# Two-layer modulated trunk with spatial-gating, attention and state-space mixers and an MLP

A Trainium2 kernel in Tile, and a series of changes to it. Each change is traced through the code, then its result is given.

The kernel keeps 256 prompt and 128 sample columns of `x` in SBUF and runs two layers of `mixers` and `mlp` over them. Weights arrive as 4 KiB-per-partition units through `raw`, are split into F32R `whi` and `wlo`, and the PE sums three products per block into PSUM banks of the tags `acc`, `mx` and `yy`. Modulation columns `mod` are made by `ada`, whose pairs are spread over the start block, over every sixth weight unit (`flow`) and over the calls of `entry` (`gap`). In `mixers`, the generator `chores` carries the spatial mix, attention and state-space work and is advanced by one step at each `side()`, between the weight products. Semaphores come from the tracked reads and writes of each tile, and a slot returns to its tag when every read and write of its tile is done.

## The inputs

The reference program's inputs, by name, type and shape:

~~~text
x_prompt: float32 [1, 256, 1024]
x_sample: float32 [8, 16, 1024]
c_prompt: float32 [1, 1024]
c_sample: float32 [8, 1024]
cache_attn_k: float32 [2, 8, 128, 2, 64]
cache_attn_v: float32 [2, 8, 128, 2, 64]
state_ssm: float32 [2, 8, 16, 64, 128]
state_conv: float32 [2, 8, 3, 1536]
w_ada: float32 [2, 1024, 6144]
b_ada: float32 [2, 6144]
g_mix: float32 [2, 1024]
w_in: float32 [2, 1024, 7440]
sinks: float32 [2, 8]
conv_w: float32 [2, 4, 1536]
conv_b: float32 [2, 1536]
dt_bias: float32 [2, 16]
a_log: float32 [2, 16]
d_skip: float32 [2, 16]
ssm_norm_w: float32 [2, 1024]
gm_ln_g: float32 [2, 512]
gm_ln_b: float32 [2, 512]
gm_w_s: float32 [2, 4, 128, 128]
gm_b_s: float32 [2, 4, 128]
w_attn_o: float32 [2, 512, 1024]
w_ssm_o: float32 [2, 1024, 1024]
w_gm_o: float32 [2, 512, 1024]
w_out: float32 [2, 1024, 1024]
g_ff: float32 [2, 1024]
w_ff1: float32 [2, 1024, 4096]
w_ff2: float32 [2, 4096, 1024]
g_final: float32 [1024]
~~~

## The kernel

This version passes the check below. Parts that the changes do not touch are left out, as marked.

~~~python
import math
from contextlib import ExitStack
import numpy as np
import concourse.bass as bass
import concourse.tile as tile
from concourse import mybir
from concourse._compat import with_exitstack
F32 = mybir.dt.float32
F32R = mybir.dt.float32r
AF = mybir.ActivationFunctionType
ALU = mybir.AluOpType
AX = mybir.AxisListType
L = 2
D = 1024
T = 384
NP = 256
KD = 8
U = 1024
UKV = 544
EPS = 1e-6
GC = math.sqrt(2.0 / math.pi)
NEG = -1e30
AHEAD = 1000
SPARE = (6, 6)
FIRST = 2
def _layout(*fields):
    at, out = 0, {}
    for name, width in fields:
        out[name] = (at, width)
        at += width
    return out, at
SM, SMW = _layout(
    ("b_ada", 48), ("g_mix", 8), ("g_ff", 8), ("ssm_w", 8), ("conv_w", 48), ("conv_b", 12),
    ("dskip", 8), ("sink_s", 2), ("dt_bias", 16), ("a_log", 16), ("sinks", 8),
)
CN, CNW = _layout(
# ... lines 37 to 39 left out
GM, GMW = _layout(("ln_g", 512), ("ln_b", 512), ("bs", 512), ("wp", 512), ("ws", 512))
GROUPS, NU = _layout(
    ("gu", 4), ("gv", 4), ("q", 4), ("xbc", 12), ("gm", 12), ("attn", 12), ("z", 8), ("ssm", 16), ("out", 8), ("ff1", 32), ("ff2", 32),
)
XBC = [0, 1, 2, 3, 8, 10, 4, 5, 6, 7, 9, 11]
ADA = [(k, 8 + k) for k in range(8)] + [(k, k + 1) for k in range(16, 24, 2)] + [(24 + k, 32 + k) for k in range(8)] + [(k, k + 1) for k in range(40, 48, 2)]
@with_exitstack
def trunk_kernel(ctx, tc, x_in, c_in, w_ada, sm_in, gf_in, cn_in, wst, wkv, gmc, kc_in, vc_in, hs_in, cs_in,
                 y_out, kp_out, vp_out, sp_out, ks_out, vs_out, ss_out, co_out, gv_out):
    nc = tc.nc
    pe, act, dve, pool, sp = nc.tensor, nc.scalar, nc.vector, nc.gpsimd, nc.sync
    cpool = ctx.enter_context(tc.tile_pool(name="cpool", bufs=1))
    wpool = ctx.enter_context(tc.tile_pool(name="wpool", bufs=1))
    pspool = ctx.enter_context(tc.tile_pool(name="pspool", bufs=1, space=bass.MemoryType.PSUM))
    ids = [0]
    def nm(s):
        ids[0] += 1
        return f"{s}{ids[0]}"
    def psum(tag, bufs):
        return pspool.tile([128, 512], F32, tag=tag, name=nm(tag), bufs=bufs)
    def acc():
        return psum("acc", 3)
    def mx():
        return psum("mx", 3)
    def yi():
        return psum("yi", 1)
    def yy():
        return psum("yy", 1)
    def mm(out, lhsT, rhs, start, stop):
        pe.matmul(out, lhsT, rhs, start=start, stop=stop, skip_group_check=True)
    def one(shape, name):
        return cpool.tile(list(shape), F32, name=name)
    cT = one([128, KD, 32], "cT")
    sc = one([128, KD, 32], "sc")
    cn = one([128, CNW], "cn")
    sm = one([128, L, SMW], "sm")
    gfin = one([128, KD], "gfin")
    x = one([128, KD, T], "x")
    ones = one([128, 128], "ones")
    s1r = cpool.tile([128, 128], F32R, name="s1r")
    eps1 = one([128, 1], "eps1")
    eps4 = one([128, 1], "eps4")
    cpad = one([128, 2, 128], "cpad")
    sp.dma_start(out=cT, in_=c_in)
    for k in range(0, KD, 2):
        sp.dma_start(out=x[:, k:k + 2, :], in_=x_in[:, k:k + 2, :])
    sp.dma_start(out=cn, in_=cn_in)
    sp.dma_start(out=sm, in_=sm_in)
    pool.memset(ones, 1.0)
    pool.memset(eps1, EPS)
    pool.memset(eps4, 4.0 * EPS)
    pool.memset(cpad, 0.0)
    def const(name):
        o, w = CN[name]
        return cn[:, o:o + w]
    ident, t1, t1s, s1, s1s, sel = (const(n) for n in ("ident", "t1", "t1s", "s1", "s1s", "sel"))
    cos, sin = (const(n).rearrange("p (i d) -> p i d", i=3) for n in ("cos", "sin"))
    def small(l, name):
        o, w = SM[name]
        return sm[:, l, o:o + w]
    def transpose(out, in_):
        pe.transpose(out, in_, ident)
    def raw_tile():
        return wpool.tile([128, U], F32, tag="raw", name=nm("raw"), bufs=6)
    def hot():
        return tc.high_priority(offset=AHEAD)
    def split(raw, n, place=None, bufs=3):
        hi = (place or wpool).tile([128, U], F32R, tag="whi", name=nm("whi"), bufs=bufs)
        lo = (place or wpool).tile([128, U], F32R, tag="wlo", name=nm("wlo"), bufs=bufs)
        with hot():
            act.copy(hi[:, :n], raw[:, :n])
            dve.tensor_tensor(lo[:, :n], raw[:, :n], hi[:, :n].bitcast(F32), ALU.subtract)
        return hi[:, :n], lo[:, :n]
    class Stream:
        def __init__(self, l):
            self.l, self.at, self.n, self.ready = l, {}, 0, []
        def unit(self, group, *place):
            if self.ready:
                return self.ready.pop(0)
            n = self.at.get(group, 0)
            self.at[group] = n + 1
            self.n += 1
            if self.n > 8 and self.n % SPARE[self.l] == 0:
                spare(flow[self.l], 1)
            r = raw_tile()
            sp.dma_start(out=r[:, :U], in_=wst[self.l, GROUPS[group][0] + n])
            return split(r, U, *place)
        def fetch(self, group):
            self.ready.append(self.unit(group))
    def f_block(out, w, acts, k0, nk, nk_all):
        whi, wlo = w
        for k in range(nk):
            a, b = whi[:, k * 128:(k + 1) * 128], wlo[:, k * 128:(k + 1) * 128]
            hi, lo = acts[k0 + k]
            mm(out, a, hi, k0 + k == 0, False)
            mm(out, a, lo, False, False)
            mm(out, b, hi, False, k0 + k == nk_all - 1)
    def f_blocks(outs, ws, acts):
        for k in range(KD):
            f_chunk(outs, ws, acts, k)
    def f_chunk(outs, ws, acts, k):
        c = slice(k * 128, (k + 1) * 128)
        hi, lo = acts[k]
        for out, (whi, wlo) in zip(outs, ws):
            mm(out, whi[:, c], hi, k == 0, False)
            mm(out, wlo[:, c], hi, False, False)
        for out, (whi, wlo) in zip(outs, ws):
            mm(out, whi[:, c], lo, False, k == KD - 1)
    def t_group(outs, units, n, kper, acts):
        k = 0
        for whi, wlo in units:
            for kk in range(kper):
                a, b = whi[:, kk * n:(kk + 1) * n], wlo[:, kk * n:(kk + 1) * n]
                hi, lo = acts[k]
                for i in range(3):
                    c = slice(i * 128, (i + 1) * 128)
                    mm(outs[i][:, :n], hi[:, c], a, k == 0, False)
                    mm(outs[i][:, :n], lo[:, c], a, False, False)
                    mm(outs[i][:, :n], hi[:, c], b, False, k == KD - 1)
                k += 1
    def bc(ap, shape, axis):
        return ap.unsqueeze(axis).to_broadcast(list(shape))
    def bt(ap):
        return bc(ap, (128, 8, 16), 2)
    def smp(ap):
        return ap.rearrange("p (b t) -> p b t", b=8)
    def to_hl(hi, lo, t):
        act.copy(hi, t)
        dve.tensor_tensor(lo, t, hi.bitcast(F32), ALU.subtract)
    mod = {}
    def ada(l, a, b, raws=raw_tile, bank=acc):
        if l not in mod:
            mod[l] = cpool.tile([128, 48, 9], F32, tag="mod", name=nm("mod"), bufs=2)
        p = bank()
        for u in range(2):
            r = raws()
            sp.dma_start(out=r[:, :U], in_=w_ada[l, ADA.index((a, b)), u])
            for k in range(4):
                mm(p[32 * k:32 * k + 32, 0:256], sc[:, 4 * u + k, :], r[:, k * 256:(k + 1) * 256], u == 0, u == 1)
        def finish():
            s = ck()[:, 0:256]
            dve.tensor_copy(s, p[:, 0:256])
            for j in range(2):
                transpose(p[:, 256 + j * 128:384 + j * 128], s[:, j * 128:(j + 1) * 128])
            t = wpool.tile([128, 2, 9], F32, tag="adat", name=nm("adat"), bufs=2)
            dve.tensor_reduce(t, p[:, 256:512].rearrange("p (c k n) -> p c n k", c=2, k=4)[:, :, 0:9], AX.X, ALU.add)
            for j, c in enumerate((a, b)):
                pool.tensor_scalar(mod[l][:, c, :], t[:, j], small(l, "b_ada")[:, c:c + 1], None, ALU.add)
        return finish
    flow, gap = [[], []], []
    for l in range(L):
        early = ADA[:8] if l else []
        flow[0] += [(l, *p) for p in early]
        flow[l] += [(l, *p) for p in (ADA[8:22] if not l else ADA[11:20])]
    flow[0] = [p for p in flow[0] if p[0] == 0] + [p for p in flow[0] if p[0] == 1]
    gap += [(0, *p) for p in ADA[22:24]] + [(1, *p) for p in ADA[8:11]] + [(1, *p) for p in ADA[20:24]]
    def spare(queue, n):
        for p in queue[:n]:
            ada(*p)()
        del queue[:n]
    def ck():
        return wpool.tile([128, T], F32, tag="ck", name=nm("ck"), bufs=4)
    class Norm:
        def __init__(self):
            self.n, self.parts = 0, []
        def add(self, ap, last_tanh=True):
            t = wpool.tile([128, T], F32, tag="sqa", name=nm("sqa"), bufs=1) if self.n == 0 else ck()
            if self.n < KD - 1:
                act.activation(t, ap, AF.Square)
            else:
                act.activation(t[:, :NP], ap[:, :NP], AF.Square)
                pool.tensor_tensor(t[:, NP:], ap[:, NP:], ap[:, NP:], ALU.mult)
            self.n += 1
            if self.n == 6 and last_tanh:
                act.activation(wpool.tile([128, 1], F32, tag="root", name=nm("root"), bufs=1), t[:, 0:1], AF.Sqrt)
            if 1 < self.n < KD:
                dve.tensor_tensor(self.parts[0], self.parts[0], t, ALU.add)
            else:
                self.parts.append(t)
        def rstd(self, eps):
            p = mx()
            v, r = p[:, 400:403], p[:, :T]
            for j, a in enumerate(self.parts):
                for i in range(3):
                    mm(v[:, i:i + 1], a[:, i * 128:(i + 1) * 128], ones[:, 0:1], j + i == 0, j + i == 3)
            d = wpool.tile([128, 3], F32, tag="sd", name=nm("sd"), bufs=2)
            act.activation(d, v, AF.Sqrt, bias=eps, scale=1.0 / D)
            dve.reciprocal(d, d)
            g = ck()
            for i in range(3):
                c = slice(i * 128, (i + 1) * 128)
                if i == 1:
                    act.mul(g[:, c], ident, d[:, i:i + 1])
                else:
                    dve.tensor_scalar(g[:, c], ident, d[:, i:i + 1], None, ALU.mult)
                mm(r[:, c], ones, g[:, c], True, True)
            return r
    def hchunks():
        return [
            (wpool.tile([128, T], F32R, tag="hhi", name=nm("hhi"), bufs=KD),
             wpool.tile([128, T], F32R, tag="hlo", name=nm("hlo"), bufs=KD))
            for _ in range(KD)
        ]
    def modulated(l, k, rstd, which, gname, out):
        hi, lo = out
        c = which * 24 + k
        shift, scale = mod[l][:, c, :], mod[l][:, c + 8, :]
        a = wpool.tile([128, 9], F32, tag="amod", name=nm("amod"), bufs=4)
        dve.tensor_scalar(a, scale, 1.0, small(l, gname)[:, k:k + 1], ALU.add, ALU.mult)
        t = ck()
        dve.tensor_tensor(t, x[:, k, :], rstd, ALU.mult)
        act.activation(t[:, :NP], t[:, :NP], AF.Identity, bias=shift[:, 0:1], scale=a[:, 0:1])
        s = smp(t[:, NP:])
        pool.tensor_tensor(s, s, bt(a[:, 1:9]), ALU.mult)
        pool.tensor_tensor(s, s, bt(shift[:, 1:9]), ALU.add)
        to_hl(hi, lo, t)
    def entry(l, norm, which, gname):
        rstd = norm.rstd(eps1)
        for _ in range(FIRST):
            streams[l].fetch(("gu", "ff1")[which])
        n = (2, 3, 4)[2 * l + which - 1]
        later = [ada(*p) for p in gap[:2]]
        h = hchunks()
        for k in range(KD):
            modulated(l, k, rstd, which, gname, h[k])
            if k == 1:
                for f in later:
                    f()
                del gap[:2]
                spare(gap, n - 2)
        return h
    def residual(p, k, g):
        t = wpool.tile([128, 128], F32, tag="rs", name=nm("rs"), bufs=2)
        dve.tensor_tensor(smp(t), smp(p[:, NP:T]), bt(g[:, k, 1:9]), ALU.mult)
        dve.scalar_tensor_tensor(x[:, k, :NP], p[:, :NP], g[:, k, 0:1], x[:, k, :NP], ALU.mult, ALU.add)
        dve.tensor_tensor(x[:, k, NP:], x[:, k, NP:], t, ALU.add)
    act.activation(sc, cT, AF.Tanh, scale=0.5)
    dve.scalar_tensor_tensor(sc, sc, 1.0, cT, ALU.add, ALU.mult)
    dve.tensor_scalar(sc, sc, 0.5, None, ALU.mult)
    streams = [Stream(l) for l in range(L)]
    with tc.tile_pool(name="start", bufs=1) as start:
        def early():
            return start.tile([128, U], F32, tag="early", name=nm("early"), bufs=16)
        norm = Norm()
        for k in range(KD):
            norm.add(x[:, k, :])
        ada(0, 0, 8, early, mx)()
        rstd = norm.rstd(eps1)
        h0, first, ws = hchunks(), [acc(), acc(), acc(), yy()], []
        for k in range(KD):
            if k:
                ada(0, k, 8 + k, early, mx)()
            modulated(0, k, rstd, 0, "g_mix", h0[k])
            if k > 1 and k < 6:
                ws.append(streams[0].unit("gu", start, 4))
            if k == 5:
                for j in range(k):
                    f_chunk([p[:, :T] for p in first], ws, h0, j)
            if k > 4:
                f_chunk([p[:, :T] for p in first], ws, h0, k)
    sp.dma_start(out=gfin, in_=gf_in)
    dve.tensor_copy(s1r, s1)
    def mixers(l, pa, st, h):
        def tm(dt=F32):
            return pa.tile([128, 512], dt, tag="tm", name=nm("tm"), bufs=14)
        def quad(dt=F32):
            return pa.tile([128, 4, T], dt, tag="quad", name=nm("quad"), bufs=4)
        def wide(shape):
            return pa.tile([128, *shape], F32, tag="wide", name=nm("wide"), bufs=3)
        def tiny(shape):
            return pa.tile([128, *shape], F32, tag="tiny", name=nm("tiny"), bufs=10)
        def single(shape, name, dt=F32):
            return pa.tile([128, *shape], dt, tag=name, name=nm(name), bufs=1)
        cols = [slice(i * 128, (i + 1) * 128) for i in range(3)]
        def gelu2(out, p, n):
            a = tm()[:, :n]
            with hot():
                act.activation(a, p, AF.Square)
                dve.tensor_scalar(a, a, GC * 0.044715, GC, ALU.mult, ALU.add)
                dve.tensor_tensor(a, a, p, ALU.mult)
                act.activation(a, a, AF.Tanh)
                dve.scalar_tensor_tensor(out, a, 1.0, p, ALU.add, ALU.mult)
        u = quad()
        for c0, c1 in ((0, FIRST), (FIRST, 4)):
            ps = [acc() for _ in range(c0, c1)] if l else first[c0:c1]
            if l:
                f_blocks([p[:, :T] for p in ps], [st.unit("gu") for _ in ps], h)
            for c, p in zip(range(c0, c1), ps):
                gelu2(u[:, c], p[:, :T], T)
        outs = [mx() for _ in range(3)]
        t_group(outs, [st.unit("gv") for _ in range(4)], 512, 2, h)
        gml = [tm() for _ in range(5)]
        for n, t in enumerate(gml):
            sp.dma_start(out=t, in_=gmc[l, :, n * 512:(n + 1) * 512])
        lg, lb, gbs, wp, ws = gml
        for w, mk in ((wp, t1), (ws, t1s)):
            wv = w.rearrange("p (g t) -> p g t", g=4)
            pool.tensor_tensor(wv, wv, bc(mk, (128, 4, 128), 1), ALU.mult)
        vg = []
        for i in range(3):
            v = tm()
            gelu2(v, outs[i], 512)
            st6 = tiny((6,))
            mv = tiny((2,))
            dve.bn_stats(st6, v)
            dve.bn_aggr(mv, st6)
            vg.append((v, mv))
        for v, mv in vg:
            act.activation(mv[:, 1:2], mv[:, 1:2], AF.Sqrt, bias=eps4)
            dve.reciprocal(mv[:, 1:2], mv[:, 1:2])
            dve.tensor_scalar(v, v, mv[:, 0:1], mv[:, 1:2], ALU.subtract, ALU.mult)
            pool.tensor_tensor(v, v, lg, ALU.mult)
            pool.tensor_tensor(v, v, lb, ALU.add)
        sp.dma_start(out=gv_out[l], in_=vg[2][0])
        outs = [acc() for _ in range(3)]
        units = []
        for n in range(4):
            r = raw_tile()
            sp.dma_start(out=r[:, :UKV], in_=wkv[l, n])
            units.append(split(r, UKV))
        t_group(outs, units, 272, 2, h)
        kv = single((3, 272), "kv")
        for i in range(3):
            with hot():
                act.copy(kv[:, i, :], outs[i][:, :272])
        dt, dta = single((3, 16), "dt"), single((3, 16), "dta")
        nega, raw, e, z, z2 = tiny((16,)), tiny((3, 16)), tiny((3, 16)), tiny((3, 16)), tiny((3, 16))
        act.activation(nega, small(l, "a_log"), AF.Exp)
        dve.tensor_tensor(raw, kv[:, :, 256:272], bc(small(l, "dt_bias"), (128, 3, 16), 1), ALU.add)
        dve.scalar_tensor_tensor(e, raw, -1.0, raw, ALU.mult, ALU.min)
        act.activation(e, e, AF.Exp)
        dve.tensor_scalar(z, e, 2.0, None, ALU.add)
        dve.reciprocal(z, z)
        dve.tensor_tensor(z, z, e, ALU.mult)
        dve.tensor_tensor(z2, z, z, ALU.mult)
        dve.tensor_scalar(e, z2, 1.0 / 15, None, ALU.mult)
        for n in (13, 11, 9, 7, 5, 3):
            dve.scalar_tensor_tensor(e, e, 1.0 / n, z2, ALU.add, ALU.mult)
        dve.scalar_tensor_tensor(e, e, 1.0, z, ALU.add, ALU.mult)
        dve.tensor_scalar(raw, raw, 0.0, None, ALU.max)
        dve.scalar_tensor_tensor(dt, e, 2.0, raw, ALU.mult, ALU.add)
        dve.scalar_tensor_tensor(dta, dt, -1.0, bc(nega, (128, 3, 16), 1), ALU.mult, ALU.mult)
        dtr = single((2, 3, 16), "dtr", F32R)
        to_hl(dtr[:, 0], dtr[:, 1], dta)
# ... lines 384 to 393 left out
        def rope(src, heads, i):
            v = src.rearrange("p (h d) -> p h d", d=64)
            x1, x2 = v[:, :, 0:8], v[:, :, 8:16]
            c, s = bc(cos[:, i], (128, heads, 8), 1), bc(sin[:, i], (128, heads, 8), 1)
            t = [pa.tile([128, 8, 8], F32, tag="rt", name=nm("rt"), bufs=4) for _ in range(4)]
            for dst, a, b in zip(t, (x1, x2, x2, x1), (c, s, c, s)):
                pool.tensor_tensor(dst[:, :heads], a, b, ALU.mult)
            pool.tensor_tensor(x1, t[0][:, :heads], t[1][:, :heads], ALU.subtract)
            pool.tensor_tensor(x2, t[2][:, :heads], t[3][:, :heads], ALU.add)
# ... lines 403 to 414 left out
        def sums():
            p = mx()
            two = dta[:, 0:2].rearrange("p i h -> p (i h)")
            for o, w, r in ((0, t1, two), (32, t1s, dta[:, 2]), (48, s1, two), (80, s1s, dta[:, 2]), (96, ones, dsel)):
                mm(p[:, o:o + r.shape[1]], w, r, True, True)
            act.activation(ex, p[:, 0:240], AF.Exp)
# ... lines 421 to 423 left out
        def turn_k():
            p = mx()
            for i in range(3):
                transpose(p[:, cols[i]], kv[:, i, 0:128])
            act.copy(kT, p[:, :T])
        def turn_q(i):
            p = mx()
            for g in range(4):
                transpose(p[:, g * 128:(g + 1) * 128], qs[i][:, g * 128:(g + 1) * 128])
            if i < 2:
                act.copy(qT[:, :, cols[i]], p.rearrange("p (g t) -> p g t", g=4))
            else:
                act.copy(qTs.rearrange("p b g q -> p g b q"), p.rearrange("p (g b q) -> p g b q", g=4, b=8))
        ghi, glo = quad(F32R), quad(F32R)
        gm = [(ghi[:, g], glo[:, g]) for g in range(4)]
        def mix(i):
            gb = gbs.rearrange("p (g t) -> p g t", g=4)
            w = ws if i == 2 else wp
            p = mx()
            for g in range(4):
                c = slice(g * 128, (g + 1) * 128)
                mm(p[:, c], vg[i][0][:, c], w[:, c], True, True)
            t = tm()
            tv = t.rearrange("p (g t) -> p g t", g=4)
            if i < 2:
                dve.tensor_tensor(t, p, gbs, ALU.add)
            else:
                dve.tensor_tensor(
                    t.rearrange("p (g b q) -> p g b q", g=4, b=8), p.rearrange("p (g b q) -> p g b q", g=4, b=8),
                    bc(gb[:, :, 0:16], (128, 4, 8, 16), 2), ALU.add)
            dve.scalar_tensor_tensor(tv, u[:, :, cols[i]], 0.5, tv, ALU.mult, ALU.mult)
            to_hl(ghi[:, :, cols[i]], glo[:, :, cols[i]], tv)
# ... lines 456 to 484 left out
        def turn_p(i, ng, es, kh):
            pts = []
            for kt in range(i + 1):
                p = mx()
                for g in range(ng):
                    transpose(p[:, g * 128:(g + 1) * 128], es[kh][:, g, kt * 128:(kt + 1) * 128])
                pt = tm()
                act.copy(pt[:, :ng * 128], p[:, :ng * 128])
                pts.append(pt)
            return pts
        def values(i, ng, po, kh, pts):
            for kt, pt in enumerate(pts):
                mm(po[64 * kh:64 * kh + 64, :ng * 128], kv[:, kt, 128 + 64 * kh:192 + 64 * kh], pt[:, :ng * 128],
                   kt == 0, kt == i)
        def attended(i, g0, ng, po):
            pv = po[:, :ng * 128].rearrange("p (g t) -> p g t", g=ng)
            act.copy(ahi[:, g0:g0 + ng, cols[i]], pv)
            dve.tensor_tensor(alo[:, g0:g0 + ng, cols[i]], pv, ahi[:, g0:g0 + ng, cols[i]].bitcast(F32), ALU.subtract)
        def attn_sample():
            kc, vc = wide((8, 144)), wide((8, 128))
            sp.dma_start(out=kc[:, :, 0:128], in_=kc_in[l])
            sp.dma_start(out=vc, in_=vc_in[l])
            pool.tensor_copy(kc[:, :, 128:144], smp(kT[:, NP:]))
            pcs, pns = [tm() for _ in range(2)], [tm() for _ in range(2)]
            for kh in range(2):
                pool.memset(pns[kh], 0.0)
            for hf in range(2):
                pk = [mx()[:, 0:288].rearrange("p (r k) -> p r k", r=2) for _ in range(2)]
                for kh in range(2):
                    w = slice(64 * kh, 64 * kh + 64)
                    for r in range(2):
                        for b2 in range(2):
                            b = (hf * 2 + r) * 2 + b2
                            mm(pk[kh][64 * b2:64 * b2 + 64, r], qTs[w, b].rearrange("p g q -> p (g q)"), kc[w, b], True, True)
                for kh in range(2):
                    e = tm()[:, 0:288].rearrange("p (r k) -> p r k", r=2)
                    den = softmax_rows(pk[kh], 2, small(l, "sink_s")[:, kh:kh + 1].to_broadcast([128, 2]), e)
                    pc = pcs[kh].rearrange("p (r k) -> p r k", r=4)[:, hf * 2:hf * 2 + 2]
                    pool.tensor_tensor(pc, e[:, :, 0:128], bc(den, (128, 2, 128), 2), ALU.mult)
                    for b2 in range(2):
                        w = slice(64 * b2, 64 * b2 + 64)
                        for r in range(2):
                            pr = hf * 2 + r
                            o = pr * 128 + (2 * pr + b2) * 16
                            dve.tensor_scalar(pns[kh][w, o:o + 16], e[w, r, 128:144], den[w, r:r + 1], None, ALU.mult)
                yield
            po = yi()
            for kh in range(2):
                w = slice(64 * kh, 64 * kh + 64)
                pts = []
                for src in (pns[kh], pcs[kh]):
                    p = mx()
                    for r in range(4):
                        transpose(p[:, r * 128:(r + 1) * 128], src[:, r * 128:(r + 1) * 128])
                    pt = tm()
                    act.copy(pt, p)
                    pts.append(pt)
                yield
                mm(po[w, :], kv[:, 2, 128 + 64 * kh:192 + 64 * kh], pts[0], True, False)
                for b in range(8):
                    c = slice(b * 64, (b + 1) * 64)
                    mm(po[w, c], vc[:, b, w], pts[1][:, c], False, True)
            pv = po.rearrange("p (b g q) -> p g b q", b=8, g=4)
            for g in range(4):
                o = smp(ahi[:, g, NP:])
                act.copy(o, pv[:, g])
                dve.tensor_tensor(smp(alo[:, g, NP:]), pv[:, g], o.bitcast(F32), ALU.subtract)
# ... lines 552 to 559 left out
        def conv(c):
            side()
            p = acc()
            f_block(p[:, :T], st.unit("xbc"), h, 0, KD, KD)
            xp = tm()[:, 0:411]
            xsm = xp[:, 259:411].rearrange("p (b t) -> p b t", b=8)
            pool.memset(xp[:, 0:3], 0.0)
            pool.tensor_copy(xsm[:, :, 0:3], cst[:, c])
            with hot():
                act.copy(xp[:, 3:259], p[:, :NP])
                act.copy(xsm[:, :, 3:19], smp(p[:, NP:T]))
            pool.tensor_copy(cout[:, c, 0, :], xp[:, 256:259])
            pool.tensor_copy(cout[:, c, 1:9, :], xsm[:, :, 16:19])
            y = tm()
            n = slice(0, 408)
            act.activation(y[:, n], xp[:, n], AF.Identity, bias=cb[:, c:c + 1], scale=cw[:, c, 0:1])
            for i in range(1, 4):
                dve.scalar_tensor_tensor(y[:, n], xp[:, i:i + 408], cw[:, c, i:i + 1], y[:, n], ALU.mult, ALU.add)
            act.activation(xp[:, n], y[:, n], AF.Tanh)
            q = pa.tile([128, T], F32, tag="xs" if c < 8 else "bc", name=nm("xs"), bufs=8 if c < 8 else 4)
            dve.scalar_tensor_tensor(q[:, :NP], xp[:, :NP], 1.0, y[:, :NP], ALU.add, ALU.mult)
            ths, ys = (a[:, 259:411].rearrange("p (b t) -> p b t", b=8)[:, :, 0:16] for a in (xp, y))
            dve.scalar_tensor_tensor(smp(q[:, NP:]), ths, 1.0, ys, ALU.add, ALU.mult)
            xs[c] = q
        def heads(ap):
            return ap.rearrange("p (h d) -> p h d", h=8)
        def hb_(ap):
            return bc(ap, (128, 8, 64), 2)
        def ssd(g):
# ... lines 589 to 608 left out
            def scaled(i):
                p = mx()
                for c in range(4):
                    transpose(p[:, c * 128:(c + 1) * 128], xs[4 * g + c][:, cols[i]])
                a, b = tm(), tm()
                dve.tensor_tensor(heads(a), heads(p), hb_(dt[:, i, hs]), ALU.mult)
                pool.tensor_tensor(heads(b), heads(a), hb_(erest[i][:, hs]), ALU.mult)
                xdt.append(a)
                xde.append(b)
# ... lines 618 to 636 left out
            to_hl(xr[0], xr[1], xde[2])
            def decay(hq, i):
                h0 = 8 * g + 4 * hq
                rs = [tm(F32R).rearrange("p (h t) -> p h t", h=4) for _ in range(2)]
                for j, e in enumerate((pool, dve)):
                    e.tensor_tensor(
                        rs[j], bc(t1, (128, 4, 128), 1), bc(dtr[:, j, i, h0:h0 + 4].bitcast(F32), (128, 4, 128), 2), ALU.mult)
                return rs
            def mask(hq, i, rs):
                p = mx()
                for j in range(2):
                    mm(p, s1r, rs[j].rearrange("p h t -> p (h t)"), j == 0, j == 1)
                m = tm().rearrange("p (h t) -> p h t", h=4)
                act.activation(m, p.rearrange("p (h t) -> p h t", h=4), AF.Exp)
                dve.tensor_tensor(m, m, bc(cbm[:, i], (128, 4, 128), 1), ALU.mult)
                return m
            def within(hq, i, m):
                p = yy()
                yb = [p[:, c * 128:(c + 1) * 128] for c in range(2)]
                for c in range(2):
                    for hh in range(2):
                        o = (4 * hq + 2 * c + hh) * 64
                        mm(yb[c][64 * hh:64 * hh + 64], xdt[i][:, o:o + 64], m[:, 2 * c + hh], c == 0, i == 0)
                if i:
                    for c in range(2):
                        o = (2 * hq + c) * 128
                        mm(yb[c], yin[i][:, o:o + 128], ident, False, True)
                for c in range(2):
                    k = 4 * g + 2 * hq + c
                    y = xs[k][:, cols[i]]
                    dve.scalar_tensor_tensor(y, y, small(l, "dskip")[:, k:k + 1], yb[c], ALU.mult, ALU.add)
            py = yi()
            def sample(n, b, hb):
                r = slice(32 * (b // 2), 32 * (b // 2) + 32)
                hn = tm()
                mm(py[r, :], cpad[:, b % 2, r], hb, n < 4, n >= 4)
                bm = pa.tile([128, 2, 128], F32R, tag="bm", name=nm("bm"), bufs=2)
                dve.tensor_scalar(bm, btr.bitcast(F32), sel[:, b:b + 1], None, ALU.mult)
                p = mx()
                mm(p, bm[:, 0], xr[0], True, False)
                mm(p, bm[:, 0], xr[1], False, False)
                mm(p, bm[:, 1], xr[0], False, True)
                pool.tensor_tensor(heads(hn), heads(hb), hb_(decb[:, b, hs]), ALU.mult)
                dve.tensor_tensor(hn, hn, p, ALU.add)
                sp.dma_start(out=ss_out[l, :, b, half], in_=hn)
            def state(b):
                hb = tm()
                sp.dma_start(out=hb, in_=hs_in[l, :, b, half])
                return hb
            todo = [(0, 0), (1, 0), (0, 1), (1, 1), (0, 2), (1, 2)]
            order = (0, 2, 4, 6, 1, 3, 5, 7)
            hb, rs, m = state(order[0]), decay(*todo[0]), None
            yield
            for n, b in enumerate(order):
                if n < 7:
                    nxt = state(order[n + 1])
                if m is not None:
                    within(*todo[n - 1], m)
                    m = None
                if n < 4:
                    m = mask(*todo[n], rs)
                    if n < 3:
                        rs = decay(*todo[n + 1])
                sample(n, b, hb)
                hb = nxt
                yield
            yin[2] = tm()
            dve.tensor_tensor(heads(yin[2]), heads(py), hb_(ecum[2][:, hs]), ALU.mult)
            ms = [mask(*a, decay(*a)) for a in todo[4:]]
            yield
            for a, m in zip(todo[4:], ms):
                within(*a, m)
        def chores():
            sums()
            turn_k()
            mix(0)
            yield
            turn_q(0)
            mix(1)
            yield
            a = (0, 0, 4, 128)
            es = scores(*a)
            turn_q(1)
            mix(2)
            yield
            pts = [turn_p(0, 4, es, kh)for kh in range(2)]
            turn_q(2)
            yield
            po = yi()
            for kh in range(2):
                values(0, 4, po, kh, pts[kh])
            attended(0, 0, 4, po)
            for g0 in (0, 2):
                es = scores(1, g0, 2, 256)
                yield
                po = yi()
                pts = turn_p(1, 2, es, 0)
                yield
                values(1, 2, po, 0, pts)
                pts = turn_p(1, 2, es, 1)
                yield
                values(1, 2, po, 1, pts)
                attended(1, g0, 2, po)
            yield from attn_sample()
            yield from ssd(0)
            yield from ssd(1)
        work = chores()
        def side():
            next(work, None)
        for c in XBC:
            conv(c)
        sp.dma_start(out=co_out[l], in_=cout)
        mgt = [wide((3, T)) for _ in range(3)]
        mg = [mgt[k // 3][:, k % 3] for k in range(KD)]
        def gate(group):
            side()
            p = acc()
            f_block(p[:, :T], st.unit(group), h, 0, KD, KD)
            t = ck()
            with hot():
                act.activation(t, p[:, :T], AF.Tanh, scale=0.5)
            return t
        def half_branch(group, acts, first):
            for n in range(0, KD, 2):
                gs = [gate(group), gate(group)]
                side()
                whi, wlo = st.unit(group)
                for j in range(2):
                    p = acc()
                    f_block(p[:, :T], (whi[:, j * 512:(j + 1) * 512], wlo[:, j * 512:(j + 1) * 512]), acts, 0, 4, 4)
                    o = mg[n + j] if first else gs[j]
                    with hot():
                        dve.scalar_tensor_tensor(o, gs[j], 1.0, p[:, :T], ALU.add, ALU.mult)
                    if not first:
                        pool.tensor_tensor(mg[n + j], mg[n + j], o, ALU.add)
        half_branch("gm", gm, True)
        half_branch("attn", attn, False)
        sq = Norm()
        for c in range(KD):
            side()
            p = acc()
            f_block(p[:, :T], st.unit("z"), h, 0, KD, KD)
            t = ck()
            with hot():
                act.activation(t, p[:, :T], AF.Tanh, scale=0.5)
                dve.scalar_tensor_tensor(t, t, 1.0, p[:, :T], ALU.add, ALU.mult)
            if c == 4:
                for _ in work:
                    pass
            dve.tensor_tensor(xs[c], xs[c], t, ALU.mult)
            sq.add(xs[c], False)
        rstd = sq.rstd(eps4)
        gs = [gate("ssm") for _ in range(2)]
        sh, sl = [quad(F32R), quad(F32R)], [quad(F32R), quad(F32R)]
        ssm = []
        for c in range(KD):
            dve.scalar_tensor_tensor(xs[c], xs[c], small(l, "ssm_w")[:, c:c + 1], rstd, ALU.mult, ALU.mult)
            hi, lo = sh[c // 4][:, c % 4], sl[c // 4][:, c % 4]
            to_hl(hi, lo, xs[c])
            ssm.append((hi, lo))
        m2 = hchunks()
        for n in range(KD):
            g = gs.pop(0)
            p = acc()
            f_block(p[:, :T], st.unit("ssm"), ssm, 0, KD, KD)
            if n < KD - 2:
                gs.append(gate("ssm"))
            with hot():
                dve.scalar_tensor_tensor(g, g, 1.0, p[:, :T], ALU.add, ALU.mult)
            dve.tensor_tensor(mg[n], mg[n], g, ALU.add)
            to_hl(m2[n][0], m2[n][1], mg[n])
        gh = cpool.tile([128, KD, 9], F32, tag="gh", name=nm("gh"), bufs=1)
        dve.tensor_scalar(gh, mod[l][:, 16:24, :], 0.5, None, ALU.mult)
        norm = Norm()
        for n in range(KD):
            p = acc()
            f_block(p[:, :T], st.unit("out"), m2, 0, KD, KD)
            residual(p, n, gh)
            norm.add(x[:, n, :])
        return norm
    def mlp(l, pb, st, h):
        f = []
        ps = [acc() for _ in range(FIRST)]
        f_blocks([p[:, :T] for p in ps], [st.unit("ff1") for _ in ps], h)
        for n in range(32):
            if n < FIRST:
                p = ps[n]
            else:
                p = acc()
                f_block(p[:, :T], st.unit("ff1"), h, 0, KD, KD)
            t = ck()
            act.activation(t, p[:, :T], AF.Relu)
            dve.tensor_tensor(t, t, t, ALU.mult)
            hi = pb.tile([128, T], F32R, tag="fhi", name=nm("fhi"), bufs=32)
            lo = pb.tile([128, T], F32R, tag="flo", name=nm("flo"), bufs=32)
            to_hl(hi, lo, t)
            f.append((hi, lo))
        norm = Norm()
        for n in range(KD):
            p = acc()
            for q in range(4):
                f_block(p[:, :T], st.unit("ff2"), f, q * 8, 8, 32)
            residual(p, n, mod[l][:, 40:48, :])
            norm.add(x[:, n, :])
        return norm
    for l in range(L):
        with tc.tile_pool(name=f"pa{l}", bufs=1, reuse_waits="tile") as pa:
            norm = mixers(l, pa, streams[l], entry(l, norm, 0, "g_mix") if l else h0)
        with tc.tile_pool(name=f"pb{l}", bufs=1, reuse_waits="tile") as pb:
            norm = mlp(l, pb, streams[l], entry(l, norm, 1, "g_ff"))
    rstd = norm.rstd(eps1)
    for k in range(KD):
        dve.scalar_tensor_tensor(x[:, k, :], x[:, k, :], gfin[:, k:k + 1], rstd, ALU.mult, ALU.mult)
        sp.dma_start(out=y_out[:, k, :], in_=x[:, k, :])
def _blocks(w):
    l, k, n = w.shape
    return w.reshape(l, k // 128, 128, n // 128, 128).transpose(0, 3, 2, 1, 4).reshape(l, n // 128, 128, k)
def _rows(w, per):
    l, k, n = w.shape
    return w.reshape(l, k // 128 // per, per, 128, n).transpose(0, 1, 3, 2, 4).reshape(l, k // 128 // per, 128, per * n)
def _pairs(w):
    b = _blocks(w)
    l, n, p, k = b.shape
    return b.reshape(l, n // 2, 2, p, k).transpose(0, 1, 3, 2, 4).reshape(l, n // 2, p, 2 * k)
def _host(i):
# ... lines 862 to 868 left out
    o["c"] = c.reshape(KD, 128, 32).transpose(1, 0, 2)
    wa = ins["w_ada"].reshape(L, 2, 4, 128, 48, 128)
    o["w_ada"] = np.stack([wa[:, :, :, :, list(p)].transpose(0, 1, 3, 2, 4, 5).reshape(L, 2, 128, U) for p in ADA], axis=1)
    def cols(v):
        return v.reshape(L, -1, 128).transpose(0, 2, 1)
    def rep(v):
        return np.broadcast_to(v[:, None, :], (L, 128, v.shape[-1]))
    sinks = ins["sinks"]
    srow = np.arange(128) % 64 // 16
    s = {
        "b_ada": cols(ins["b_ada"]), "g_mix": cols(ins["g_mix"]), "g_ff": cols(ins["g_ff"]), "ssm_w": cols(ins["ssm_norm_w"]),
        "conv_w": ins["conv_w"].reshape(L, 4, 12, 128).transpose(0, 3, 2, 1).reshape(L, 128, 48),
        "conv_b": cols(ins["conv_b"]), "dskip": cols(np.repeat(ins["d_skip"], 64, axis=1)),
# ... lines 882 to 886 left out
    a = np.arange(128)
    same = a[:, None] // 16 == a[None, :] // 16
    le, gt = a[:, None] <= a[None, :], a[:, None] > a[None, :]
    pos = np.stack([a, a + 128, 512 + a % 16], axis=1).astype(f)
    inv = (f(500000.0) ** (-np.arange(8, dtype=f) * f(2.0 / 16))).astype(f)
    ang = (pos[:, :, None] * inv).astype(f).astype(np.float64)
    k = {
        "ident": np.eye(128), "t1": le, "t1s": le & same, "s1": gt, "s1s": gt & same,
        "sel": a[:, None] // 16 == np.arange(8),
        "cos": np.cos(ang).reshape(128, 24), "sin": np.sin(ang).reshape(128, 24),
    }
# ... lines 898 to 905 left out
    def half(g, b):
        out = []
        for n in range(4):
            out += [g[:, 2 * n], g[:, 2 * n + 1], b[:, n]]
        return np.stack(out, axis=1)
# ... lines 911 to 931 left out
_INS = ["x", "c", "w_ada", "sm", "gf", "cn", "wst", "wkv", "gmc", "kc", "vc", "hs", "cs"]
_OUTS = [
# ... lines 934 to 936 left out
def kernel(**inputs):
# ... lines 938 to 942 left out
    for name in _INS:
        a = np.ascontiguousarray(host[name])
        arrays[f"in_{name}_dram"] = a
        args.append(nc.dram_tensor(f"in_{name}_dram", a.shape, F32, kind="ExternalInput").ap())
    for name, shape in _OUTS:
        args.append(nc.dram_tensor(f"out_{name}_dram", shape, F32, kind="ExternalOutput").ap())
# ... lines 949 to 964 left out
~~~

## The check

Each version is built for the chip and then run in the instruction-level simulator with its race detector on. The run must end, and the outputs must be finite and agree with the reference within bounds. A version can fail by a data race (a PSUM bank conflict among them), a semaphore race, a deadlock, NaN or inf, wrong values, a read of memory that it has not written, or a refusal by the build. The simulator fills memory that was never written with NaN and refuses most reads of bytes that still belong to an earlier tile. Tile gives a tile its slot at its first write; tiles of one tag take their slots in the order in which the code first writes them, while other ready work may be reordered; a deadlock over slots is found when the kernel is built.

## Change 1, to the kernel above

~~~diff
--- before.py
+++ after.py
@@ -100,10 +100,10 @@
     def transpose(out, in_):
         pe.transpose(out, in_, ident)
     def raw_tile():
-        return wpool.tile([128, U], F32, tag="raw", name=nm("raw"), bufs=6)
+        return wpool.tile([128, U], F32, tag="raw", name=nm("raw"), bufs=4)
     def hot():
         return tc.high_priority(offset=AHEAD)
-    def split(raw, n, place=None, bufs=3):
+    def split(raw, n, place=None, bufs=4):
         hi = (place or wpool).tile([128, U], F32R, tag="whi", name=nm("whi"), bufs=bufs)
         lo = (place or wpool).tile([128, U], F32R, tag="wlo", name=nm("wlo"), bufs=bufs)
         with hot():
@@ -183,8 +183,8 @@
                 transpose(p[:, 256 + j * 128:384 + j * 128], s[:, j * 128:(j + 1) * 128])
             t = wpool.tile([128, 2, 9], F32, tag="adat", name=nm("adat"), bufs=2)
             dve.tensor_reduce(t, p[:, 256:512].rearrange("p (c k n) -> p c n k", c=2, k=4)[:, :, 0:9], AX.X, ALU.add)
-            for j, c in enumerate((a, b)):
-                pool.tensor_scalar(mod[l][:, c, :], t[:, j], small(l, "b_ada")[:, c:c + 1], None, ALU.add)
+            two = slice(a, b + 1, b - a)
+            dve.tensor_tensor(mod[l][:, two, :], t, bc(small(l, "b_ada")[:, two], (128, 2, 9), 2), ALU.add)
         return finish
     flow, gap = [[], []], []
     for l in range(L):
@@ -240,20 +240,22 @@
              wpool.tile([128, T], F32R, tag="hlo", name=nm("hlo"), bufs=KD))
             for _ in range(KD)
         ]
-    def modulated(l, k, rstd, which, gname, out):
+    def modulated(l, k, rstd, which, gname, out, place):
         hi, lo = out
         c = which * 24 + k
         shift, scale = mod[l][:, c, :], mod[l][:, c + 8, :]
         a = wpool.tile([128, 9], F32, tag="amod", name=nm("amod"), bufs=4)
         dve.tensor_scalar(a, scale, 1.0, small(l, gname)[:, k:k + 1], ALU.add, ALU.mult)
-        t = ck()
+        t = place()[:, :T]
         dve.tensor_tensor(t, x[:, k, :], rstd, ALU.mult)
-        act.activation(t[:, :NP], t[:, :NP], AF.Identity, bias=shift[:, 0:1], scale=a[:, 0:1])
         s = smp(t[:, NP:])
         pool.tensor_tensor(s, s, bt(a[:, 1:9]), ALU.mult)
         pool.tensor_tensor(s, s, bt(shift[:, 1:9]), ALU.add)
-        to_hl(hi, lo, t)
-    def entry(l, norm, which, gname):
+        act.activation(hi[:, :NP], t[:, :NP], AF.Identity, bias=shift[:, 0:1], scale=a[:, 0:1])
+        dve.tensor_scalar(t[:, :NP], t[:, :NP], a[:, 0:1], shift[:, 0:1], ALU.mult, ALU.add)
+        act.copy(hi[:, NP:], t[:, NP:])
+        dve.tensor_tensor(lo, t, hi.bitcast(F32), ALU.subtract)
+    def entry(l, norm, which, gname, place):
         rstd = norm.rstd(eps1)
         for _ in range(FIRST):
             streams[l].fetch(("gu", "ff1")[which])
@@ -261,7 +263,7 @@
         later = [ada(*p) for p in gap[:2]]
         h = hchunks()
         for k in range(KD):
-            modulated(l, k, rstd, which, gname, h[k])
+            modulated(l, k, rstd, which, gname, h[k], place)
             if k == 1:
                 for f in later:
                     f()
@@ -279,7 +281,7 @@
     streams = [Stream(l) for l in range(L)]
     with tc.tile_pool(name="start", bufs=1) as start:
         def early():
-            return start.tile([128, U], F32, tag="early", name=nm("early"), bufs=16)
+            return start.tile([128, U], F32, tag="early", name=nm("early"), bufs=14)
         norm = Norm()
         for k in range(KD):
             norm.add(x[:, k, :])
@@ -289,7 +291,7 @@
         for k in range(KD):
             if k:
                 ada(0, k, 8 + k, early, mx)()
-            modulated(0, k, rstd, 0, "g_mix", h0[k])
+            modulated(0, k, rstd, 0, "g_mix", h0[k], lambda: start.tile([128, T], F32, tag="h", name=nm("h"), bufs=6))
             if k > 1 and k < 6:
                 ws.append(streams[0].unit("gu", start, 4))
             if k == 5:
@@ -841,9 +843,9 @@
         return norm
     for l in range(L):
         with tc.tile_pool(name=f"pa{l}", bufs=1, reuse_waits="tile") as pa:
-            norm = mixers(l, pa, streams[l], entry(l, norm, 0, "g_mix") if l else h0)
+            norm = mixers(l, pa, streams[l], entry(l, norm, 0, "g_mix", lambda: pa.tile([128, 512], F32, tag="tm", name=nm("tm"), bufs=14)) if l else h0)
         with tc.tile_pool(name=f"pb{l}", bufs=1, reuse_waits="tile") as pb:
-            norm = mlp(l, pb, streams[l], entry(l, norm, 1, "g_ff"))
+            norm = mlp(l, pb, streams[l], entry(l, norm, 1, "g_ff", lambda: pb.tile([128, T], F32, tag="h", name=nm("h"), bufs=4)))
     rstd = norm.rstd(eps1)
     for k in range(KD):
         dve.scalar_tensor_tensor(x[:, k, :], x[:, k, :], gfin[:, k:k + 1], rstd, ALU.mult, ALU.mult)
~~~

The change resizes the `raw`, `whi`/`wlo` and `early` slots, writes both `mod` columns in one strided add, and computes `modulated`'s prompt columns directly into `hi`, staging `t` in a caller-given tile. Two things are to be checked: whether `hi` plus `lo` equals the modulated value in every column, and whether the resized tags together with the new `h` tiles fit in SBUF.

For the 256 prompt columns `t` first holds `x[:, k, :]` times `rstd`. The `AF.Identity` activation reads it into `hi[:, :NP]`; the DVE then rewrites those columns of `t` in place with the same scale and shift, ordered behind that read by the tracked access to `t`. The 128 sample columns get two `pool` steps and `act.copy(hi[:, NP:], t[:, NP:])`. The final subtraction reads the finished `t` and `hi`, so `lo` takes up any rounding difference between the engines, and `hi` plus `lo` gives all 384 columns. In `finish`, `slice(a, b + 1, b - a)` picks exactly columns `a` and `b`.

`raw`, `whi` and `wlo` go from 6+3+3 to 4+4+4 slots of 4 KiB, 48 KiB both times. `start` holds 56+9+32 = 97 KiB, `pb` 96+6 = 102 KiB, and `pa` lends its unchanged `tm`. With about 24 KiB in `cpool` and 81 KiB in `wpool`, `pb` reaches 207 KiB; the Trainium skill's page "SBUF — State Buffer" gives about 208 KiB usable. Each staging tile is last read by its own subtraction, each `raw` tile by its split or its `ada` products and each `early` tile by its products, so the slots return.

Verdict: it passes the check.

Result: the version passed the check.

## Change 2, on top of change 1

~~~diff
--- before.py
+++ after.py
@@ -112,15 +112,16 @@
         return hi[:, :n], lo[:, :n]
     class Stream:
         def __init__(self, l):
-            self.l, self.at, self.n, self.ready = l, {}, 0, []
+            self.l, self.at, self.n, self.ready, self.part = l, {}, 0, [], iter(())
         def unit(self, group, *place):
             if self.ready:
                 return self.ready.pop(0)
             n = self.at.get(group, 0)
             self.at[group] = n + 1
             self.n += 1
-            if self.n > 8 and self.n % SPARE[self.l] == 0:
-                spare(flow[self.l], 1)
+            if self.n > 8 and self.n % SPARE[self.l] == 0 and flow[self.l]:
+                self.part = ada(*flow[self.l].pop(0))
+            next(self.part, None)
             r = raw_tile()
             sp.dma_start(out=r[:, :U], in_=wst[self.l, GROUPS[group][0] + n])
             return split(r, U, *place)
@@ -170,22 +171,26 @@
     def ada(l, a, b, raws=raw_tile, bank=acc):
         if l not in mod:
             mod[l] = cpool.tile([128, 48, 9], F32, tag="mod", name=nm("mod"), bufs=2)
+        w = [raws() for _ in range(2)]
+        for u in range(2):
+            sp.dma_start(out=w[u][:, :U], in_=w_ada[l, ADA.index((a, b)), u])
+        yield
         p = bank()
         for u in range(2):
-            r = raws()
-            sp.dma_start(out=r[:, :U], in_=w_ada[l, ADA.index((a, b)), u])
             for k in range(4):
-                mm(p[32 * k:32 * k + 32, 0:256], sc[:, 4 * u + k, :], r[:, k * 256:(k + 1) * 256], u == 0, u == 1)
-        def finish():
-            s = ck()[:, 0:256]
-            dve.tensor_copy(s, p[:, 0:256])
-            for j in range(2):
-                transpose(p[:, 256 + j * 128:384 + j * 128], s[:, j * 128:(j + 1) * 128])
-            t = wpool.tile([128, 2, 9], F32, tag="adat", name=nm("adat"), bufs=2)
-            dve.tensor_reduce(t, p[:, 256:512].rearrange("p (c k n) -> p c n k", c=2, k=4)[:, :, 0:9], AX.X, ALU.add)
-            two = slice(a, b + 1, b - a)
-            dve.tensor_tensor(mod[l][:, two, :], t, bc(small(l, "b_ada")[:, two], (128, 2, 9), 2), ALU.add)
-        return finish
+                mm(p[32 * k:32 * k + 32, 0:256], sc[:, 4 * u + k, :], w[u][:, k * 256:(k + 1) * 256], u == 0, u == 1)
+        s = ck()[:, 0:256]
+        dve.tensor_copy(s, p[:, 0:256])
+        yield
+        for j in range(2):
+            transpose(p[:, 256 + j * 128:384 + j * 128], s[:, j * 128:(j + 1) * 128])
+        t = wpool.tile([128, 2, 9], F32, tag="adat", name=nm("adat"), bufs=2)
+        dve.tensor_reduce(t, p[:, 256:512].rearrange("p (c k n) -> p c n k", c=2, k=4)[:, :, 0:9], AX.X, ALU.add)
+        two = slice(a, b + 1, b - a)
+        dve.tensor_tensor(mod[l][:, two, :], t, bc(small(l, "b_ada")[:, two], (128, 2, 9), 2), ALU.add)
+    def finish(step):
+        for _ in step:
+            pass
     flow, gap = [[], []], []
     for l in range(L):
         early = ADA[:8] if l else []
@@ -195,7 +200,7 @@
     gap += [(0, *p) for p in ADA[22:24]] + [(1, *p) for p in ADA[8:11]] + [(1, *p) for p in ADA[20:24]]
     def spare(queue, n):
         for p in queue[:n]:
-            ada(*p)()
+            finish(ada(*p))
         del queue[:n]
     def ck():
         return wpool.tile([128, T], F32, tag="ck", name=nm("ck"), bufs=4)
@@ -261,12 +266,15 @@
             streams[l].fetch(("gu", "ff1")[which])
         n = (2, 3, 4)[2 * l + which - 1]
         later = [ada(*p) for p in gap[:2]]
+        for _ in range(2):
+            for p in later:
+                next(p)
         h = hchunks()
         for k in range(KD):
             modulated(l, k, rstd, which, gname, h[k], place)
             if k == 1:
-                for f in later:
-                    f()
+                for p in later:
+                    finish(p)
                 del gap[:2]
                 spare(gap, n - 2)
         return h
@@ -285,12 +293,12 @@
         norm = Norm()
         for k in range(KD):
             norm.add(x[:, k, :])
-        ada(0, 0, 8, early, mx)()
+        finish(ada(0, 0, 8, early, mx))
         rstd = norm.rstd(eps1)
         h0, first, ws = hchunks(), [acc(), acc(), acc(), yy()], []
         for k in range(KD):
             if k:
-                ada(0, k, 8 + k, early, mx)()
+                finish(ada(0, k, 8 + k, early, mx))
             modulated(0, k, rstd, 0, "g_mix", h0[k], lambda: start.tile([128, T], F32, tag="h", name=nm("h"), bufs=6))
             if k > 1 and k < 6:
                 ws.append(streams[0].unit("gu", start, 4))
@@ -322,12 +330,8 @@
                 act.activation(a, a, AF.Tanh)
                 dve.scalar_tensor_tensor(out, a, 1.0, p, ALU.add, ALU.mult)
         u = quad()
-        for c0, c1 in ((0, FIRST), (FIRST, 4)):
-            ps = [acc() for _ in range(c0, c1)] if l else first[c0:c1]
-            if l:
-                f_blocks([p[:, :T] for p in ps], [st.unit("gu") for _ in ps], h)
-            for c, p in zip(range(c0, c1), ps):
-                gelu2(u[:, c], p[:, :T], T)
+        for c, p in enumerate(first):
+            gelu2(u[:, c], p[:, :T], T)
         outs = [mx() for _ in range(3)]
         t_group(outs, [st.unit("gv") for _ in range(4)], 512, 2, h)
         gml = [tm() for _ in range(5)]
@@ -709,6 +713,7 @@
             for a, m in zip(todo[4:], ms):
                 within(*a, m)
         def chores():
+            yield
             sums()
             turn_k()
             mix(0)
@@ -774,6 +779,8 @@
         half_branch("gm", gm, True)
         half_branch("attn", attn, False)
         sq = Norm()
+        sh, sl = [quad(F32R), quad(F32R)], [quad(F32R), quad(F32R)]
+        ssm = [(sh[c // 4][:, c % 4], sl[c // 4][:, c % 4]) for c in range(KD)]
         for c in range(KD):
             side()
             p = acc()
~~~

The change makes `ada` a stepped generator advanced by `Stream.unit`, adds a leading yield to `chores`, adds an earlier allocation of `sh`/`sl`, and feeds `gelu2` from `first` in `mixers`. Two things are to be checked: whether each `ada` held in `part` writes its `mod` columns before they are read, and whether `first` holds the current layer's `gu` products whenever `mixers` reads it.

`Stream.unit` starts a pair when `self.n` is a multiple of 6 above 8, and each unit runs one step by `next(self.part, None)`. A pair begun at unit n loads there, multiplies at n+1 and writes `mod` at n+2. The `GROUPS` widths through `out` sum to 80, and the twelfth pair, begun at 78, writes columns 31 and 39 at 80, before `entry` reads them. This place holds.

`first` is made once, in the start block, as `[acc(), acc(), acc(), yy()]`. `for c, p in enumerate(first):` now runs in both layers, so three `acc` tiles have readers in layer 1 and hold 3 of 3 slots until then. In layer 0 the `outs = [acc() for _ in range(3)]` for `kv` finds none, so its `t_group` cannot start. Its four units keep 4 of 4 `whi` slots, and later loads fill the 4 `raw` slots.

Layer 1's `gelu2` writes `tm` tiles of `pa1` behind those that `entry` writes there, and these need layer 0's finished `x`, hence `kv`. The circle closes when the kernel is built. Layer 1 would also read layer 0's products, but no value is ever computed.

Verdict: it deadlocks.

Result: the version deadlocked.

~~~text
DeadlockException: Deadlock detected!
Tile acc139_706 (needed by I-733, InstMatmult from kernel.py::69) is waiting for a slot of tag 'acc' of pool 'pspool' (bufs=3); all of that tag's slots are held by acc35_171, acc36_172, acc37_173.
Tile whi168_846 (needed by I-848, InstTensorCopy from kernel.py::110) is waiting for a slot of tag 'whi' of pool 'wpool' (bufs=4); all of that tag's slots are held by whi143_711, whi146_717, whi149_723, whi152_729.
Tile raw177_863 (needed by I-865, InstDMACopy from kernel.py::176) is waiting for a slot of tag 'raw' of pool 'wpool' (bufs=4); all of that tag's slots are held by raw167_844, raw170_850, raw173_856, raw176_862.
If the tiles on a line above must be live at the same time, raise bufs= for their tag or give some of them another tag.
  line 958, in kernel: with tile.TileContext(nc) as tc:
~~~

## Change 3, to the kernel above

~~~diff
--- before.py
+++ after.py
@@ -81,10 +81,9 @@
     eps4 = one([128, 1], "eps4")
     cpad = one([128, 2, 128], "cpad")
     sp.dma_start(out=cT, in_=c_in)
-    for k in range(0, KD, 2):
-        sp.dma_start(out=x[:, k:k + 2, :], in_=x_in[:, k:k + 2, :])
     sp.dma_start(out=cn, in_=cn_in)
     sp.dma_start(out=sm, in_=sm_in)
+    sp.dma_start(out=gfin, in_=gf_in)
     pool.memset(ones, 1.0)
     pool.memset(eps1, EPS)
     pool.memset(eps4, 4.0 * EPS)
@@ -103,9 +102,9 @@
         return wpool.tile([128, U], F32, tag="raw", name=nm("raw"), bufs=6)
     def hot():
         return tc.high_priority(offset=AHEAD)
-    def split(raw, n, place=None, bufs=3):
-        hi = (place or wpool).tile([128, U], F32R, tag="whi", name=nm("whi"), bufs=bufs)
-        lo = (place or wpool).tile([128, U], F32R, tag="wlo", name=nm("wlo"), bufs=bufs)
+    def split(raw, n):
+        hi = wpool.tile([128, U], F32R, tag="whi", name=nm("whi"), bufs=3)
+        lo = wpool.tile([128, U], F32R, tag="wlo", name=nm("wlo"), bufs=3)
         with hot():
             act.copy(hi[:, :n], raw[:, :n])
             dve.tensor_tensor(lo[:, :n], raw[:, :n], hi[:, :n].bitcast(F32), ALU.subtract)
@@ -113,7 +112,7 @@
     class Stream:
         def __init__(self, l):
             self.l, self.at, self.n, self.ready = l, {}, 0, []
-        def unit(self, group, *place):
+        def unit(self, group):
             if self.ready:
                 return self.ready.pop(0)
             n = self.at.get(group, 0)
@@ -123,7 +122,7 @@
                 spare(flow[self.l], 1)
             r = raw_tile()
             sp.dma_start(out=r[:, :U], in_=wst[self.l, GROUPS[group][0] + n])
-            return split(r, U, *place)
+            return split(r, U)
         def fetch(self, group):
             self.ready.append(self.unit(group))
     def f_block(out, w, acts, k0, nk, nk_all):
@@ -188,11 +187,11 @@
         return finish
     flow, gap = [[], []], []
     for l in range(L):
-        early = ADA[:8] if l else []
+        early, late = ADA[:8] if l else [], ADA[20:]
         flow[0] += [(l, *p) for p in early]
-        flow[l] += [(l, *p) for p in (ADA[8:22] if not l else ADA[11:20])]
+        flow[l] += [(l, *p) for p in (ADA[8:20] if not l else ADA[11:18])]
     flow[0] = [p for p in flow[0] if p[0] == 0] + [p for p in flow[0] if p[0] == 1]
-    gap += [(0, *p) for p in ADA[22:24]] + [(1, *p) for p in ADA[8:11]] + [(1, *p) for p in ADA[20:24]]
+    gap += [(0, *p) for p in ADA[20:24]] + [(1, *p) for p in ADA[8:11]] + [(1, *p) for p in ADA[18:20]] + [(1, *p) for p in ADA[20:24]]
     def spare(queue, n):
         for p in queue[:n]:
             ada(*p)()
@@ -280,24 +279,20 @@
     with tc.tile_pool(name="start", bufs=1) as start:
         def early():
             return start.tile([128, U], F32, tag="early", name=nm("early"), bufs=16)
+        ada(0, 0, 8, early)()
         norm = Norm()
         for k in range(KD):
+            if k % 4 == 0:
+                sp.dma_start(out=x[:, k:k + 4, :], in_=x_in[:, k:k + 4, :])
             norm.add(x[:, k, :])
-        ada(0, 0, 8, early, mx)()
         rstd = norm.rstd(eps1)
-        h0, first, ws = hchunks(), [acc(), acc(), acc(), yy()], []
+        h0 = hchunks()
         for k in range(KD):
             if k:
-                ada(0, k, 8 + k, early, mx)()
+                ada(0, k, 8 + k, early)()
             modulated(0, k, rstd, 0, "g_mix", h0[k])
-            if k > 1 and k < 6:
-                ws.append(streams[0].unit("gu", start, 4))
-            if k == 5:
-                for j in range(k):
-                    f_chunk([p[:, :T] for p in first], ws, h0, j)
-            if k > 4:
-                f_chunk([p[:, :T] for p in first], ws, h0, k)
-    sp.dma_start(out=gfin, in_=gf_in)
+            if k > 3 and k < 4 + FIRST:
+                streams[0].fetch("gu")
     dve.tensor_copy(s1r, s1)
     def mixers(l, pa, st, h):
         def tm(dt=F32):
@@ -321,9 +316,8 @@
                 dve.scalar_tensor_tensor(out, a, 1.0, p, ALU.add, ALU.mult)
         u = quad()
         for c0, c1 in ((0, FIRST), (FIRST, 4)):
-            ps = [acc() for _ in range(c0, c1)] if l else first[c0:c1]
-            if l:
-                f_blocks([p[:, :T] for p in ps], [st.unit("gu") for _ in ps], h)
+            ps = [acc() for _ in range(c0, c1)]
+            f_blocks([p[:, :T] for p in ps], [st.unit("gu") for _ in ps], h)
             for c, p in zip(range(c0, c1), ps):
                 gelu2(u[:, c], p[:, :T], T)
         outs = [mx() for _ in range(3)]
@@ -699,12 +693,15 @@
                         rs = decay(*todo[n + 1])
                 sample(n, b, hb)
                 hb = nxt
-                yield
+                if n > 4:
+                    yield
+                elif n % 1 == 0:
+                    yield
             yin[2] = tm()
             dve.tensor_tensor(heads(yin[2]), heads(py), hb_(ecum[2][:, hs]), ALU.mult)
-            ms = [mask(*a, decay(*a)) for a in todo[4:]]
-            yield
-            for a, m in zip(todo[4:], ms):
+            for a in todo[4:]:
+                m = mask(*a, decay(*a))
+                yield
                 within(*a, m)
         def chores():
             sums()
@@ -738,11 +735,13 @@
                 values(1, 2, po, 1, pts)
                 attended(1, g0, 2, po)
             yield from attn_sample()
+            yield
             yield from ssd(0)
+            yield
             yield from ssd(1)
         work = chores()
         def side():
-            next(work, None)
+            return next(work, 0) is None
         for c in XBC:
             conv(c)
         sp.dma_start(out=co_out[l], in_=cout)
@@ -780,9 +779,6 @@
             with hot():
                 act.activation(t, p[:, :T], AF.Tanh, scale=0.5)
                 dve.scalar_tensor_tensor(t, t, 1.0, p[:, :T], ALU.add, ALU.mult)
-            if c == 4:
-                for _ in work:
-                    pass
             dve.tensor_tensor(xs[c], xs[c], t, ALU.mult)
             sq.add(xs[c], False)
         rstd = sq.rstd(eps4)
~~~

The change moves the `gu` products into `mixers`, redistributes `ada` pairs between `flow` and `gap`, adds yields to `chores`, and removes the loop that runs `work` out. Two things are to be checked: whether every `within` update of `xs[c]` precedes its multiplication in the `z` loop, and whether `entry` takes pairs from `gap` so that each `mod` column is written before `residual` or `gh` reads it.

`conv` calls `side()` 12 times, the two `half_branch` calls 24 times and the `z` loop 8 times. With `for _ in work:` gone, only these calls put `within` before `dve.tensor_tensor(xs[c], xs[c], t, ALU.mult)`, and no line makes `work` end first. The printed yields number 38, so by them `work` ends at the 39th call, at `c` = 2, in time for `xs[4]`; yields in lines left out could delay it. Such a delay would touch only values of `xs[c]`, which `conv` has written in full, and values are compared after the run ends.

`ADA[20:24]` are the pairs of columns 40 to 47. For layer 0 `flow[0]` now stops at `ADA[8:20]`, so `gap` alone carries these four pairs. The first `entry` has `n` = 2: `later` takes columns 40 to 43, and `spare(gap, n - 2)` takes nothing. `mlp` then calls `residual(p, n, mod[l][:, 40:48, :])`, and at `n` = 4 it reads column 44 of `mod[0]`. Its writer stands in layer 1's first `entry`, later in the code, hence ordered behind the read.

The bytes are unwritten when read. Further on, the three entries take 2+3+4 = 9 of 13 pairs, so layer 1 lacks columns 40 to 47 too, but layer 0 meets the fault first.

Verdict: it reads memory that it has not written, or goes out of bounds.

Result: the version read memory that it had not written, or went out of bounds.

~~~text
RuntimeError: Attempt to read data for sbuf tensor mod1_89 (id: 17) accessed memory that's uninitialized
~~~

## Change 4, to the kernel above

~~~diff
--- before.py
+++ after.py
@@ -321,9 +321,8 @@
                 dve.scalar_tensor_tensor(out, a, 1.0, p, ALU.add, ALU.mult)
         u = quad()
         for c0, c1 in ((0, FIRST), (FIRST, 4)):
-            ps = [acc() for _ in range(c0, c1)] if l else first[c0:c1]
-            if l:
-                f_blocks([p[:, :T] for p in ps], [st.unit("gu") for _ in ps], h)
+            ps = [acc() for _ in range(c0, c1)]
+            f_blocks([p[:, :T] for p in ps], [st.unit("gu") for _ in ps], h)
             for c, p in zip(range(c0, c1), ps):
                 gelu2(u[:, c], p[:, :T], T)
         outs = [mx() for _ in range(3)]
@@ -699,12 +698,15 @@
                         rs = decay(*todo[n + 1])
                 sample(n, b, hb)
                 hb = nxt
-                yield
+                if n > 4:
+                    yield
+                elif n % 1 == 0:
+                    yield
             yin[2] = tm()
             dve.tensor_tensor(heads(yin[2]), heads(py), hb_(ecum[2][:, hs]), ALU.mult)
-            ms = [mask(*a, decay(*a)) for a in todo[4:]]
-            yield
-            for a, m in zip(todo[4:], ms):
+            for a in todo[4:]:
+                m = mask(*a, decay(*a))
+                yield
                 within(*a, m)
         def chores():
             sums()
~~~

The change makes `mixers` compute the `gu` products with `f_blocks` in both layers, keeping the start block's `first` products, and gives `ssd` one yield per tail item. Two things are to be checked: whether `st.unit("gu")` in `mixers` returns the `gu` weights for both layers, and whether every `within` update of `xs[c]` precedes its multiplication in the `z` loop.

`Stream.unit` counts per group: `n = self.at.get(group, 0)`, then `self.at[group] = n + 1`, and it loads `wst[self.l, GROUPS[group][0] + n]`. The start block still calls `streams[0].unit("gu", start, 4)` for `k` = 2 to 5, which takes units 0 to 3 and leaves the count at 4. Layer 0 enters `mixers` with `h0` and an empty `ready`, so its four `st.unit("gu")` calls load units 4 to 7. `gu` starts at 0 and is 4 wide; units 4 to 7 are the `gv` weights.

Layer 1's count starts at 0, so its units are right. In layer 0, however, `f_blocks` multiplies `h` by `gv` weights, and `gelu2` turns that into `u` for all 384 columns, while the correct sums in `first` go unread. `mix` multiplies `u` into `ghi` and `glo`, so `x` is wrong for prompt and samples alike, and layer 1 inherits it.

In `ssd` only one yield is added per call. `ssd(1)` updates `xs[4]` to `xs[7]`, and `for _ in work:` at `c == 4` still runs it out before their multiplication. The printed yields through `ssd(0)` number 25, against 36 `side()` calls before the `z` loop.

Verdict: it gives wrong values.

Result: the version gave wrong values.

~~~text
output 0 (1, 256, 1024): relative error 4.347e-01 (under 2e-2 is asked for); farthest at (0, 235, 27): 3.4494388103485107 for -0.08730022609233856
output 1 (8, 16, 1024): relative error 4.213e-01 (under 2e-2 is asked for); farthest at (3, 4, 482): 0.5469596982002258 for -3.022146701812744
output 2 (2, 1, 128, 2, 64): relative error 2.610e-01 (under 2e-2 is asked for); farthest at (1, 0, 75, 0, 46): -0.193813756108284 for 1.5205658674240112
output 3 (2, 1, 128, 2, 64): relative error 2.515e-01 (under 2e-2 is asked for); farthest at (1, 0, 112, 1, 46): 1.5658854246139526 for -0.09340335428714752
output 4 (2, 1, 16, 64, 128): relative error 4.149e-01 (under 2e-2 is asked for); farthest at (1, 0, 11, 24, 113): 0.7685344815254211 for 1.8469393253326416
[cut]
~~~
